# A change to a kernel

A Trainium2 kernel in raw Bass. Each change is traced through the code before it is run; then its result is given, and at the end why.

## The inputs

From the reference program:

~~~python
D_MODEL = 1024
BATCH = 1
SEQ = 128
DEPTH = 1
DEC_BATCH = 1
DEC_SEQ = 1024
PAST_LEN = 256
GRID_W = 64
A_HEADS = 4
A_HEAD_DIM = 64
A_WIDTH = A_HEADS * A_HEAD_DIM
CHUNK = 128
POOL_WINDOWS = (2, 4, 8, 16)
POOL_GROUP = 64
B_WIDTH = len(POOL_WINDOWS) * POOL_GROUP
C_HEADS = 8
QK_NOPE = 64
QK_ROPE = 32
V_DIM = 64
Q_LORA = 384
KV_LORA = 256
C_WIDTH = C_HEADS * V_DIM
MIX_WIDTH = A_WIDTH + B_WIDTH + C_WIDTH
ROPE_AXIS = QK_ROPE // 2
ROPE_THETA = 10000.0
Q_BLOCK = 128
ATTN_SCALE = (QK_NOPE + QK_ROPE) ** -0.5
OFF_U = 0
OFF_V = OFF_U + A_WIDTH
OFF_P = OFF_V + A_WIDTH
OFF_CQ = OFF_P + B_WIDTH
OFF_CKV = OFF_CQ + Q_LORA
OFF_KR = OFF_CKV + KV_LORA
PROJ_COLS = OFF_KR + QK_ROPE
N_EXPERTS = 16
EXPERT_FF = 1024
EC_CAPACITY = 2
NORM_EPS = 1e-6
kernel_name = "hybrid_diffusion_ec_mla_step"
_drawn_inputs = setup_inputs
def setup_inputs(seed: int = 0) -> dict:
    key = jax.random.key(seed)
    ks = jax.random.split(key, 26)
    f32 = jnp.float32
    def nrm(k, shape, scale):
        return jax.random.normal(k, shape, f32) * scale
    return {
        "x_prompt": nrm(ks[0], (BATCH, SEQ, D_MODEL), 1.0),
        "x_sample": nrm(ks[1], (DEC_BATCH, DEC_SEQ, D_MODEL), 1.0),
        "cache_ckv": nrm(ks[2], (DEC_BATCH, DEPTH, PAST_LEN, KV_LORA), 1.0),
        "cache_krope": nrm(ks[3], (DEC_BATCH, DEPTH, PAST_LEN, QK_ROPE), 1.0),
        "c": nrm(ks[4], (DEC_BATCH, D_MODEL), 1.0),
        "c_ctx": nrm(ks[5], (D_MODEL,), 1.0),
        "w_ada": nrm(ks[6], (DEPTH, D_MODEL, 6 * D_MODEL), 0.5 * D_MODEL ** -0.5),
        "b_ada": nrm(ks[7], (DEPTH, 6 * D_MODEL), 0.01),
        "norm1_g": 1.0 + nrm(ks[8], (DEPTH, D_MODEL), 0.05),
        "norm2_g": 1.0 + nrm(ks[9], (DEPTH, D_MODEL), 0.05),
        "w_in": nrm(ks[10], (DEPTH, D_MODEL, PROJ_COLS), D_MODEL ** -0.5),
        "w_s": nrm(ks[11], (DEPTH, A_HEADS, CHUNK, CHUNK), CHUNK ** -0.5),
        "b_s": 1.0 + nrm(ks[12], (DEPTH, A_HEADS, CHUNK), 0.1),
        "w_pool": nrm(ks[13], (DEPTH, len(POOL_WINDOWS), POOL_GROUP, POOL_GROUP), POOL_GROUP ** -0.5),
        "pool_scale": 1.0 + nrm(ks[14], (DEPTH, B_WIDTH), 0.1),
        "q_norm_g": 1.0 + nrm(ks[15], (DEPTH, Q_LORA), 0.05),
        "w_qb": nrm(ks[16], (DEPTH, Q_LORA, C_HEADS * (QK_NOPE + QK_ROPE)), Q_LORA ** -0.5),
        "kv_norm_g": 1.0 + nrm(ks[17], (DEPTH, KV_LORA), 0.05),
        "w_kvb": nrm(ks[18], (DEPTH, KV_LORA, C_HEADS * (QK_NOPE + V_DIM)), KV_LORA ** -0.5),
        "w_out": nrm(ks[19], (DEPTH, MIX_WIDTH, D_MODEL), MIX_WIDTH ** -0.5),
        "w_router": nrm(ks[20], (DEPTH, D_MODEL, N_EXPERTS), D_MODEL ** -0.5),
        "w_e1": nrm(ks[21], (DEPTH, N_EXPERTS, D_MODEL, EXPERT_FF), D_MODEL ** -0.5),
        "w_e3": nrm(ks[22], (DEPTH, N_EXPERTS, D_MODEL, EXPERT_FF), D_MODEL ** -0.5),
        "w_e2": nrm(ks[23], (DEPTH, N_EXPERTS, EXPERT_FF, D_MODEL), EXPERT_FF ** -0.5),
        "final_norm_g": 1.0 + nrm(ks[24], (D_MODEL,), 0.05),
    }
def setup_inputs(seed=0):
    import zlib
    import numpy as np
    out = dict(_drawn_inputs(seed))
    spreads = {}
    factors = {'cache_ckv': 8.0,
     'cache_krope': 8.0,
     'b_ada': 4.416,
     'norm2_g': 5.258,
     'b_s': 4.629,
     'pool_scale': 4.017,
     'q_norm_g': 8.0}
    for name, (base, spread) in spreads.items():
        noise = np.random.default_rng([zlib.crc32(name.encode()), seed]).standard_normal(out[name].shape)
        drawn = base * np.exp(spread * noise) if base else spread * noise
        out[name] = __import__('jax').numpy.asarray(drawn.astype(out[name].dtype))
    for name, factor in factors.items():
        out[name] = (out[name] * factor).astype(out[name].dtype)
    return out
~~~

## The kernel

This version passes the check below. Parts that the changes do not touch are left out, as marked.

~~~python
from contextlib import ExitStack
import numpy as np
import concourse.bass as bass
from concourse import mybir
ALU = mybir.AluOpType
ACT = mybir.ActivationFunctionType
F32 = mybir.dt.float32
U32 = mybir.dt.uint32
AX_X = mybir.AxisListType.X
P = 128
D = 1024
KD = D // P
NS, NPR = 1024, 128
T = NS + NPR
NT = T // P
GROUPS = [(0, 512), (512, 512), (1024, 128)]
GTILES = [range(0, 4), range(4, 8), range(8, 9)]
PAST = 256
KEYS = NS + PAST
ALLK = KEYS + NPR
HEADS, NOPE, ROPE, VD = 8, 64, 32, 64
QK = NOPE + ROPE
QL, KVL = 384, 256
SCALE = float(QK) ** -0.5
OFF_V, OFF_P, OFF_CQ, OFF_CKV, OFF_KR, COLS = 256, 512, 768, 1152, 1408, 1440
NE, FF = 16, 1024
CAPS, CAPP = 2 * NS // NE, 2 * NPR // NE
CAP = CAPS + CAPP
EPS = 1e-6
PAD = 8
# ... lines 31 to 36 stand in the diff
    inv = np.zeros((P, 2, FLAT), np.float32)
    for g, w in enumerate((2, 4, 8, 16)):
        left, right = w // 2, w - 1 - w // 2
        for n, at in ((NS, FLAT_AT[0]), (NPR, FLAT_AT[2])):
# ... lines 41 to 53 left out
    q_rope = np.concatenate([np.ones((NOPE, T), np.float32), cos, sin])
    k_rope = np.concatenate([sin, sin, cos, cos])
    return {
        "eye_ones": eye_ones,
# ... lines 58 to 63 stand in the diff
    jobs += [("h", g, k, "DA"[k % 2]) for g in range(3) for k in range(KD)]
    jobs += [("ada", 0, "D"), ("mod", 0, "D")]
# ... lines 66 to 79 left out
    jobs += [("pool", m, g, "A") for m in range(2) for g in range(3)]
    jobs += [("cache_c", "D"), ("cache_r", "D"), ("new", "D")]
# ... lines 82 to 88 stand in the diff
    OUT = [sum(j[-1] == JOBS[n][-1] for j in JOBS[:n + 1]) for n in range(len(JOBS))]
    ctx = ExitStack()
    with ctx:
        def sb(name, shape, dt=F32):
            return ctx.enter_context(nc.sbuf_tensor(name, shape, dt))
        def sem(name):
            return ctx.enter_context(nc.semaphore(name))
        ps = ctx.enter_context(nc.psum_tensor("ps", [P, 8, 512], F32))
        bank = [ps[:, b, :] for b in range(8)]
# ... lines 98 to 100 left out
        creg = sb("creg", [P, 2 * ALLK])
        def view(region, at, *dims):
            n = int(np.prod(dims))
            v = region[:, at:at + n]
            if len(dims) == 2:
                return v.rearrange("p (a b) -> p a b", a=dims[0])
            if len(dims) == 3:
                return v.rearrange("p (a b c) -> p a b c", a=dims[0], b=dims[1])
            return v
# ... lines 110 to 123 left out
        x_again = [view(wreg, 16384 + s * D, D) for s in range(2)]
        x2 = [view(wreg, 18432 + s * D, D) for s in range(2)]
        x2n = [view(wreg, 20480 + s * D, D) for s in range(2)]
# ... lines 127 to 135 left out
        h2T = hT
# ... lines 137 to 140 left out
        mixT = view(mreg, 0, KD, T)
# ... lines 142 to 151 left out
        b_rows = view(creg, 0, 3, 512)
        ckvT = view(creg, 0, 2, ALLK)
        aff = view(creg, 0, T)
# ... lines 155 to 163 stand in the diff
        vT = sb("vT", [P, V_ROWS])
        cond = sb("cond", [P, KD, 32])
        modT = sb("modT", [P, 2, 48])
        gain1 = sb("gain1", [P, 2, KD])
        gain2 = sb("gain2", [P, 2, KD])
        g1_rows = sb("g1_rows", [P, 2, D])
# ... lines 170 to 174 left out
        w_pool_sb = sb("w_pool_sb", [P, 2, P])
        w_r = sb("w_r", [P, KD, NE])
        rt = sb("rt", [P, 2, 512])
# ... lines 178 to 184 stand in the diff
        idx_gp = [sb(f"idx_gp{s}", [P, 1], U32) for s in range(2)]
        idx_s = sb("idx_s", [P, 1], U32)
        idx_sp = sb("idx_sp", [P, 1], U32)
        ss_x, rs_x, rx = stat[:, 0:9], stat[:, 9:18], stat[:, 18:27]
        a_max, a_neg, a_sum, a_rec = (stat[:, 28 + 4 * s:32 + 4 * s] for s in range(4))
        ss2, rs2 = stat[:, 44:46], stat[:, 46:48]
# ... lines 191 to 204 left out
        cond_ok, gain_ok = sem("cond_ok"), sem("gain_ok")
# ... lines 206 to 212 left out
        w_out_in = sem("w_out_in")
        wq_in, wkv_in, wq_ok = sem("wq_in"), sem("wkv_in"), sem("wq_ok")
        proj_mm, q_out, k_out, v_out = sem("proj_mm"), sem("q_out"), sem("k_out"), sem("v_out")
        s_mm, max_ok, neg_ok, exp_ok, rec_ok, norm_ok = (sem(s) for s in (
            "s_mm", "max_ok", "neg_ok", "exp_ok", "rec_ok", "norm_ok"))
        t_mm, t_out, pv_mm, pv_out = (sem(s) for s in ("t_mm", "t_out", "pv_mm", "pv_out"))
        xa_in = [sem(f"xa_in{s}") for s in range(2)]
        x2_st = [sem(f"x2_st{s}") for s in range(2)]
# ... lines 221 to 229 stand in the diff
        idx_ok, sidx_ok = sem("idx_ok"), sem("sidx_ok")
        rows_in = [sem(f"rows_in{s}") for s in range(2)]
        rows_p_in = [sem(f"rows_p_in{s}") for s in range(2)]
        h_mm, silu_ok, hid_ok, y_mm, y_out, tr_mm, tr_out = (sem(s) for s in (
# ... lines 234 to 240 left out
        def evicted(eng, n):
            eng.wait_ge(out_d if JOBS[n][-1] == "D" else out_a, OUT[n])
# ... lines 243 to 249 left out
        def _(sp):
            sp.dma_start(const[:], eye_ones).then_inc(const_in, 16)
# ... lines 252 to 266 left out
            for r in range(3):
                for g in range(4):
                    at = r * 2048 + g * 512
# ... lines 270 to 299 left out
            def head_weights(i):
                sp.dma_start(wq_raw, w_qb[0, :, i * 2 * QK:(i + 1) * 2 * QK].rearrange(
                    "(k p) f -> p k f", p=P)).then_inc(wq_in, 16)
                for k in range(2):
                    for part in range(2):
                        src = w_kvb[0, k * P:(k + 1) * P, i * 2 * P:(i + 1) * 2 * P]
                        src = src.rearrange("p (j c e) -> p j c e", j=2, c=2)[:, :, part, :]
                        sp.dma_start(wkv[:, k, part, :].rearrange("p (j e) -> p j e", j=2), src).then_inc(wkv_in, 16)
            head_weights(0)
            computed(sp, NUM[("pool", 1, 2)])
            sp.dma_start(w_out_sb, w_out[0].rearrange("(k p) f -> p k f", p=P)).then_inc(w_out_in, 16)
            for t in range(2):
                sp.dma_start(x_again[t], tok_rows(x_sample, x_prompt, t)).then_inc(xa_in[t], 16)
            evicted(sp, NUM[("new",)])
            sp.dma_start(new_ckv[0, 0], new_out[:, 0:KVL]).then_inc(new_st, 16)
            sp.dma_start(new_krope[0, 0], new_out[:, KVL:KVL + ROPE]).then_inc(new_st, 16)
            for i in range(1, 4):
# ... lines 317 to 322 stand in the diff
                sp.dma_start(w1[s], w_e1[0, 0, :, s * 512:(s + 1) * 512].rearrange(
                    "(k p) f -> p k f", p=P)).then_inc(w1_in[s], 16)
            for t in range(NT):
                s = t % 2
                sp.wait_ge(x2_ok, t + 1)
                sp.dma_start(x2_dram[t * P:(t + 1) * P, :], x2[s]).then_inc(x2_st[s], 16)
                if t + 2 < NT:
                    sp.dma_start(x_again[s], tok_rows(x_sample, x_prompt, t + 2)).then_inc(xa_in[s], 16)
                sp.wait_ge(x2n_ok, t + 1)
                sp.dma_start(xn_dram[t * P:(t + 1) * P, :], x2n[s]).then_inc(xn_st[s], 16)
            sp.wait_ge(o_mm, 2 * NT)
# ... lines 334 to 336 left out
            for s in range(2):
                sp.wait_ge(x2_st[s], 16 * (5 - s))
                sp.wait_ge(xn_st[s], 16 * (5 - s))
            sp.wait_ge(h2_mm, 2 * NT)
# ... lines 341 to 347 stand in the diff
                    sp.wait_ge(h_mm, e * 16 + 8 * s + 8)
                    sp.dma_start(w1[s], w_e1[0, bass.ds(e + 1, 1), :, s * 512:(s + 1) * 512].rearrange(
                        "e (k p) f -> p (e k) f", p=P)).then_inc(w1_in[s], 16)
                    sp.dma_start(w3[s], w_e3[0, bass.ds(e + 1, 1), :, s * 512:(s + 1) * 512].rearrange(
# ... lines 352 to 365 left out
        def _(pe):
            def project(n, w_at, m, g):
                g0, gn = GROUPS[g]
# ... lines 369 to 537 left out
            def attend(i, fill):
# ... lines 539 to 547 left out
                def weigh(t, half):
# ... lines 549 to 556 left out
                    for kt in tiles:
                        for j in range(2):
                            src = kt if t < NT - 1 else 0
# ... lines 560 to 586 left out
                    fill(n - 14)
# ... lines 588 to 608 stand in the diff
            with pe.Fori(0, 3) as i:
                attend(i, lambda x: queries(i + 1, x))
                keys_values(i + 1)
            attend(3, lambda x: out_proj(x) if x < 4 else None)
            def h2_turn(t):
# ... lines 614 to 662 stand in the diff
                    pe.wait_ge(rows_p_in[b], half * 16 + 16)
                if not (first and k < 2):
                    pe.wait_ge(tr_out, q - 1)
                o = bank[6 + k % 2]
                pe.transpose(o[:, 0:CAPS], x_rows[b][:, k * P:(k + 1) * P], ident)
                pe.transpose(o[:, CAPS:CAP], x_rows_p[b][0:CAPP, k * P:(k + 1) * P],
                             ident[0:CAPP, 0:CAPP]).then_inc(tr_mm, 1)
            def back(e, k, q):
                if k == 0:
                    pe.wait_ge(y_out, e * 8 + 8)
                pe.wait_ge(tr_out, q - 1)
                o = bank[6 + k % 2]
                pe.transpose(o[:, 0:P], yT[:, k, 0:CAPS], ident)
                pe.transpose(o[0:CAPP, P:2 * P], yT[:, k, CAPS:CAP], ident).then_inc(tr_mm, 1)
            def expert(half, b, first=False, final=False):
                e = half * 2 + b
                for f in range(8):
# ... lines 680 to 683 left out
                    for w, o, freed in ((w1, bank[f % 2], silu_ok), (w3, bank[2 + f % 2], hid_ok)):
                        if not (first and f < 2):
                            pe.wait_ge(freed, e * 8 + f - 1)
                        for k in range(KD):
                            if f == 0 and w is w1 and k in (0, KD - 1):
                                pe.wait_ge(tr_out, e * 16 + (8 if first else 0) - (k == 0))
# ... lines 690 to 694 left out
                for dm in range(8):
                    if not (first and dm < 2):
                        pe.wait_ge(y_out, e * 8 + dm - 1)
                    for f in range(8):
# ... lines 699 to 702 left out
                        mm = pe.matmul(bank[4 + dm % 2][:, 0:CAP], w2[f // 4][:, f % 4, dm * P:(dm + 1) * P],
                                       hidT[:, f, :], start=(f == 0), stop=(f == 7))
# ... lines 705 to 711 stand in the diff
            with pe.Fori(0, NE // 2 - 1) as i2:
# ... lines 713 to 718 left out
        def _(act):
# ... lines 720 to 730 left out
            act.activation(rs_x, rs_x, ACT.Sqrt).then_inc(sqrt_ok, 1)
            squares = 0
            for n, job in enumerate(JOBS):
                kind = job[0]
                o = bank[n % 8]
                if kind in ("ckv", "cq"):
                    g0, gn = GROUPS[job[2]]
                    src = ckvT if kind == "ckv" else cqT
                    at = g0 if job[2] < 2 or kind == "cq" else KEYS
# ... lines 740 to 775 left out
                elif kind == "pool":
                    g0, gn = GROUPS[job[2]]
                    a = act.activation(mixT[:, 2 + job[1], g0:g0 + gn], o[:, 0:gn], ACT.Copy,
                                       scale=vT[:, V_PS + job[1]:V_PS + job[1] + 1])
# ... lines 780 to 786 left out
            def attend(i):
                def turned(n, ch):
# ... lines 789 to 791 left out
                    act.activation(probT[:, 2 * (t % 2) + j, ch * 512:ch * 512 + w], bank[6][:, 0:w],
                                   ACT.Copy).then_inc(t_out, 1)
                for n in range(18):
# ... lines 795 to 803 left out
                    src = ps[:, s:s + 3, :].rearrange("p b f -> p (b f)")[:, 0:w]
                    act.activation(prob[n % 2][:, 0:w], src, ACT.Exp, bias=a_neg[:, n % 4:n % 4 + 1], scale=SCALE,
                                   accum_out=a_sum[:, n % 4:n % 4 + 1]).then_inc(exp_ok, 1)
# ... lines 807 to 811 left out
            with act.Fori(0, 3) as i:
                attend(i)
# ... lines 814 to 839 stand in the diff
                    if not (first and f < 2):
                        act.wait_ge(hid_ok, e * 8 + f - 1)
                    act.activation(silu_h[:, f % 2, :], bank[f % 2][:, 0:CAP], ACT.Silu).then_inc(silu_ok, 1)
                for dm in range(8):
                    act.wait_ge(y_mm, e * 8 + dm + 1)
                    for cnd, (a, z) in enumerate(((0, CAPS), (CAPS, CAP))):
                        ins = act.activation(yT[:, dm, a:z], bank[4 + dm % 2][:, a:z], ACT.Copy,
                                             scale=modT[:, cnd, 40 + dm:41 + dm])
                    ins.then_inc(y_out, 1)
# ... lines 849 to 851 left out
            for t in range(NT + 1):
                if t < NT:
# ... lines 854 to 856 left out
                    act.activation(fin_squares[t % 2], x_fin[t], ACT.Square, accum_out=ss_x[:, t:t + 1]).then_inc(fss_ok, 1)
                if t > 0:
                    act.wait_ge(fvar_ok, t)
                    act.activation(rs_x[:, t - 1:t], rs_x[:, t - 1:t], ACT.Sqrt).then_inc(fsqrt_ok, 1)
        @block.vector
        def _(dve):
# ... lines 863 to 870 left out
            def fold_wq(i):
                dve.wait_ge(wq_in, i * 16 + 16)
                for k in range(3):
# ... lines 874 to 876 left out
                    src = raw[:, :, NOPE:QK].rearrange("p j (b s e) -> p j b s e", b=2, s=2)
# ... lines 878 to 1018 left out
            def highest(i, n):
# ... lines 1020 to 1022 left out
                src = ps[:, s:s + 3, :].rearrange("p b f -> p (b f)")[:, 0:w]
# ... lines 1024 to 1032 left out
            def attend(i, more):
                def weighed(t):
                    dve.wait_ge(pv_mm, i * NT + t + 1)
                    dve.tensor_copy(mreg[:, bass.ds(i * T + 4 * T + t * P, P)], bank[7][:, 0:P]).then_inc(pv_out, 1)
                for n in range(18):
# ... lines 1038 to 1043 left out
                    dve.wait_ge(exp_ok, i * 18 + n + 1)
                    dve.reciprocal(a_rec[:, r:r + 1], a_sum[:, r:r + 1]).then_inc(rec_ok, 1)
                    dve.wait_ge(rec_ok, i * 18 + n + 1)
                    dve.tensor_scalar(prob[n % 2][:, 0:w], prob[n % 2][:, 0:w], a_rec[:, r:r + 1], None,
                                      ALU.mult).then_inc(norm_ok, 1)
# ... lines 1049 to 1057 left out
            keys_values(0)
            with dve.Fori(0, 3) as i:
# ... lines 1060 to 1136 stand in the diff
                    ins = dve.tensor_scalar(xsT[b][:, k, a:z], bank[6 + k % 2][:, a:z], gain2[:, cnd, k:k + 1],
                                            modT[:, cnd, 24 + k:25 + k], ALU.mult, ALU.add)
                ins.then_inc(tr_out, 1)
            def back(e, b, k, q, first=False):
                if k == 0 and not first:
                    dve.wait_ge(added, (e - 1) * 16)
                    dve.wait_ge(added_p, (e - 1) * 16)
# ... lines 1144 to 1152 stand in the diff
                    dve.wait_ge(h_mm, e * 16 + 2 * f + 2)
                    dve.tensor_tensor(hidT[:, f, :], bank[2 + f % 2][:, 0:CAP], silu_h[:, f % 2, :],
                                      ALU.mult).then_inc(hid_ok, 1)
# ... lines 1156 to 1172 left out
            for t in range(NT + 1):
# ... lines 1174 to 1177 left out
                if t > 0:
# ... lines 1179 to 1181 left out
                    dve.scalar_tensor_tensor(out=x_fin[t - 1], in0=x_fin[t - 1], scalar=rx[:, t - 1:t], in1=final_row,
                                             op0=ALU.mult, op1=ALU.mult).then_inc(fin_ok, 1)
        @block.gpsimd
        def _(pool):
            steps = [0]
            def then(ins):
                steps[0] += 1
                ins.then_inc(pool_step, 1)
# ... lines 1190 to 1193 left out
            for m in range(2):
# ... lines 1195 to 1201 left out
                if m == 1:
                    then(pool.tensor_tensor(a[:, 4:FLAT - 4], b[:, 2:FLAT - 6], b[:, 6:FLAT - 2], ALU.add))
                    then(pool.tensor_tensor(b[64:, 8:FLAT - 8], a[64:, 4:FLAT - 12], a[64:, 12:FLAT - 4], ALU.add))
                then(pool.tensor_tensor(a[0:64, :], a[0:64, :], inv_sb[0:64, m, :], ALU.mult))
                then(pool.tensor_tensor(a[64:, :], b[64:, :], inv_sb[64:, m, :], ALU.mult))
# ... lines 1207 to 1212 stand in the diff
                pool.tensor_copy(idx_g[b][:], pick_s[:, e:e + 1])
                pool.tensor_copy(idx_gp[b][0:CAPP, :], pick_p[0:CAPP, e:e + 1]).then_inc(idx_ok, 1)
# ... lines 1215 to 1221 left out
            def scatter(e, b, ready):
                pool.tensor_copy(idx_s[:], pick_s[:, e:e + 1])
                pool.tensor_copy(idx_sp[0:CAPP, :], pick_p[0:CAPP, e:e + 1]).then_inc(sidx_ok, 1)
                pool.wait_ge(sidx_ok, e + 1)
                pool.wait_ge(tr_out, ready)
                pool.indirect_dma_start(out=x2_dram, out_offset=bass.IndirectOffsetOnAxis(ap=idx_s[:], axis=0),
                                        in_=y_rows[b], in_offset=None, compute_op=ALU.add).then_inc(added, 16)
                pool.indirect_dma_start(out=x2_dram,
                                        out_offset=bass.IndirectOffsetOnAxis(ap=idx_sp[0:CAPP, :], axis=0),
                                        in_=y_rows_p[b][0:CAPP, :], in_offset=None,
# ... lines 1232 to 1238 stand in the diff
            gather(0, 0, later=False)
            gather(1, 1, later=False)
# ... lines 1241 to 1243 left out
                scatter(e, e % 2, min(e * 16 + 24, NE * 16))
Q_BANK = (1, 2, 4, 5, 0, 3)
# ... lines 1246 to 1257 stand in the diff
        'w_e1', 'w_e3', 'w_e2', 'final_norm_g']
_OUTS = [(1, NPR, D), (1, NS, D), (1, 1, NPR, KVL), (1, 1, NPR, ROPE)]
# ... lines 1260 to 1273 left out
~~~

## The check

Each version is built for the chip and then run in the instruction-level simulator with its race detector on. The run must end, and the outputs must be finite and agree with the reference within bounds. A version can fail by a data race, a semaphore race, a deadlock, NaN or inf, wrong values, a read of memory that it has not written, or a refusal by the build. The simulator fills memory that was never written with NaN and refuses most reads of bytes that still belong to an earlier tile.

## Change 1, to the kernel above

~~~diff
--- before.py
+++ after.py
@@ -31,6 +31,8 @@
 FLAT = NS + NPR + 4 * PAD
 FLAT_AT = [PAD, PAD + 512, NS + 3 * PAD]
 RING = 6
+R_TILES = (range(0, 5), range(5, 8), range(8, 9))
+PICKED = T + 1124
 V_N1, V_N2, V_C, V_PS, V_QN, V_KN, V_ROWS = 0, 8, 16, 32, 34, 37, 39
 def tables():
     eye_ones = np.concatenate([np.eye(P), np.ones((P, P))], 1).astype(np.float32)
@@ -58,6 +60,7 @@
         "inv_count": inv.reshape(P, 2 * FLAT),
         "q_rope": q_rope,
         "k_rope": k_rope,
+        "flip": np.ascontiguousarray(np.eye(P, dtype=np.float32)[::-1]),
     }
 def plan_jobs():
     jobs = [("vecs", "D"), ("w_s", "D")]
@@ -82,7 +85,7 @@
     return jobs
 def build(nc, x_prompt, x_sample, cache_ckv, cache_krope, c, c_ctx, w_ada, b_ada, norm1_g, norm2_g,
           w_in, w_s, b_s, w_pool, pool_scale, q_norm_g, w_qb, kv_norm_g, w_kvb, w_out, w_router,
-          w_e1, w_e3, w_e2, final_norm_g, eye_ones, inv_count, q_rope, k_rope,
+          w_e1, w_e3, w_e2, final_norm_g, eye_ones, inv_count, q_rope, k_rope, flip,
           y_prompt, y_sample, new_ckv, new_krope):
     JOBS = plan_jobs()
     NUM = {j[:-1]: n for n, j in enumerate(JOBS)}
@@ -155,9 +158,15 @@
         logit = view(creg, T, NT, NE)
         prob_e = view(creg, T + 144, NT, NE)
         r_stat = view(creg, T + 288, 4, NT)
-        top_val = view(creg, T + 324, CAP)
-        top_idx_f = view(creg, T + 468, CAP)
-        picked = view(creg, T + 612, 4, NE)
+        merge_mask = view(creg, T, CAPS)
+        merge_diff = view(creg, T + 144, CAPS)
+        list_val = view(creg, T + 324, 2 * CAPS)
+        list_idx_f = view(creg, T + 580, 2 * CAPS)
+        top_val = view(creg, T + 836, CAP)
+        top_idx_f = view(creg, T + 980, CAP)
+        picked = view(creg, PICKED, 4, NE)
+        list_turned = view(creg, PICKED + 64, 2 * NE)
+        flip_sb = view(creg, PICKED + 96, P)
         const = sb("const", [P, 2 * P])
         ident, ones = const[:, 0:P], const[:, P:2 * P]
         vecs = sb("vecs", [P, P])
@@ -178,7 +187,7 @@
         mod_rows = rt[:, 0, :]
         w_rot = sb("w_rot", [P, KD, ROPE])
         stat = sb("stat", [P, 48])
-        top_idx = sb("top_idx", [NE, CAP], U32)
+        list_idx = sb("list_idx", [NE, CAPS + CAP], U32)
         pick_s = sb("pick_s", [P, NE], U32)
         pick_p = sb("pick_p", [P, NE], U32)
         idx_g = [sb(f"idx_g{s}", [P, 1], U32) for s in range(2)]
@@ -221,9 +230,11 @@
         xn_st = [sem(f"xn_st{s}") for s in range(2)]
         o_mm, o_out, x2_ok, ss2_ok, var2_ok, sqrt2_ok, rec2_ok, x2n_ok = (sem(s) for s in (
             "o_mm", "o_out", "x2_ok", "ss2_ok", "var2_ok", "sqrt2_ok", "rec2_ok", "x2n_ok"))
-        h2_mm, h2_out_a, h2_out_d, lg_mm, lg_out = (sem(s) for s in (
-            "h2_mm", "h2_out_a", "h2_out_d", "lg_mm", "lg_out"))
-        r_mm, r_step, r_exp = sem("r_mm"), sem("r_step"), sem("r_exp")
+        h2_mm, h2_out, lg_mm, lg_out = (sem(s) for s in ("h2_mm", "h2_out", "lg_mm", "lg_out"))
+        tok_mm, shift_ok, r_exp, prob_ok, back_mm, aff_out = (sem(s) for s in (
+            "tok_mm", "shift_ok", "r_exp", "prob_ok", "back_mm", "aff_out"))
+        flip_in, list_ok, flip_mm, turned_ok, merged, picks_mm, picks_ok, r_step = (sem(s) for s in (
+            "flip_in", "list_ok", "flip_mm", "turned_ok", "merged", "picks_mm", "picks_ok", "r_step"))
         w1_in = [sem(f"w1_in{s}") for s in range(2)]
         w3_in = [sem(f"w3_in{s}") for s in range(2)]
         w2_in = [sem(f"w2_in{s}") for s in range(2)]
@@ -317,6 +328,8 @@
                 sp.wait_ge(wq_ok, i)
                 sp.wait_ge(proj_mm, i * 12)
                 head_weights(i)
+            sp.wait_ge(proj_mm, 48)
+            sp.dma_start(flip_sb, flip).then_inc(flip_in, 16)
             sp.wait_ge(pv_mm, 4 * NT)
             sp.wait_ge(new_st, 32)
             for s in range(2):
@@ -341,7 +354,7 @@
             for s in range(2):
                 sp.dma_start(w2[s], w_e2[0, 0, s * 512:(s + 1) * 512, :].rearrange(
                     "(k p) f -> p k f", p=P)).then_inc(w2_in[s], 16)
-            sp.wait_ge(lg_mm, 3)
+            sp.wait_ge(lg_mm, NT)
             sp.dma_start(final_row, final_norm_g.rearrange("(a d) -> a d", a=1).to_broadcast([P, D])).then_inc(frow_in, 16)
             with sp.Fori(0, NE - 1) as e:
                 for s in range(2):
@@ -588,21 +601,25 @@
                 weigh(8, 0)
                 fill(4)
                 fill(5)
-            def out_proj(x):
+            def out_proj(x, ks=range(KD)):
                 t, hf = divmod(x, 2)
-                if x == 0:
-                    pe.wait_ge(w_out_in, 16)
-                    evicted(pe, NUM[("pool", 1, 2)])
-                if hf == 0:
-                    pe.wait_ge(pv_out, 3 * NT + t + 1)
-                if x >= 4:
-                    pe.wait_ge(o_out, x - 3)
-                elif x >= 2:
-                    pe.wait_ge(exp_ok, 69 + x)
-                for k in range(KD):
-                    mm = pe.matmul(bank[O_BANK[x % 4]], mixT[:, k, t * P:(t + 1) * P],
+                if ks[0] == 0:
+                    if x == 0:
+                        pe.wait_ge(w_out_in, 16)
+                        evicted(pe, NUM[("pool", 1, 2)])
+                    if hf == 0:
+                        pe.wait_ge(pv_out, 3 * NT + t + 1)
+                    if x >= 6:
+                        pe.wait_ge(o_out, x - 1)
+                    elif x >= 4:
+                        pe.wait_ge(o_out, x - 3)
+                    elif x >= 2:
+                        pe.wait_ge(exp_ok, 69 + x)
+                for k in ks:
+                    mm = pe.matmul(bank[o_bank(x)], mixT[:, k, t * P:(t + 1) * P],
                                    w_out_sb[:, k, hf * 512:(hf + 1) * 512], start=(k == 0), stop=(k == KD - 1))
-                mm.then_inc(o_mm, 1)
+                if k == KD - 1:
+                    mm.then_inc(o_mm, 1)
             for x in range(6):
                 queries(0, x)
             keys_values(0)
@@ -614,49 +631,85 @@
                 pe.wait_ge(x2n_ok, t + 1)
                 for hf in range(2):
                     if t >= 1:
-                        pe.wait_ge(h2_out_d if hf else h2_out_a, t)
+                        pe.wait_ge(h2_out, 2 * t - 1 + hf)
                     for a in range(4):
                         kk = 4 * hf + a
                         mm = pe.transpose(bank[4 + hf][:, a * P:(a + 1) * P], x2n[t % 2][:, kk * P:(kk + 1) * P], ident)
                     mm.then_inc(h2_mm, 1)
-            def logits(g):
-                g0, gn = GROUPS[g]
-                pe.wait_ge(h2_out_a, GTILES[g][-1] + 1)
-                pe.wait_ge(h2_out_d, GTILES[g][-1] + 1)
-                if g:
-                    pe.wait_ge(lg_out, g)
-                else:
+            def logits(t):
+                pe.wait_ge(h2_out, 2 * t + 2)
+                if t == 0:
                     pe.wait_ge(w_r_in, 16)
                     pe.wait_ge(t_out, 4 * 50)
+                else:
+                    pe.wait_ge(lg_out, t)
                 for k in range(KD):
-                    mm = pe.matmul(bank[6][0:NE, 0:gn], w_r[:, k, :], h2T[:, k, g0:g0 + gn],
-                                   start=(k == 0), stop=(k == KD - 1))
+                    mm = pe.matmul(bank[6][0:NE, 0:P], w_r[:, k, :],
+                                   h2T[:, k, t * P:(t + 1) * P], start=(k == 0), stop=(k == KD - 1))
                 mm.then_inc(lg_mm, 1)
-            for t in range(2, NT):
+            def by_token(g):
+                pe.wait_ge(lg_out, R_TILES[g][-1] + 1)
+                for t in R_TILES[g]:
+                    mm = pe.transpose(bank[7][:, t * NE:(t + 1) * NE], aff[0:NE, t * P:(t + 1) * P], ident[0:NE, 0:NE])
+                mm.then_inc(tok_mm, 1)
+            def by_expert(g):
+                pe.wait_ge(prob_ok, g + 1)
+                if g:
+                    pe.wait_ge(aff_out, 1)
+                for a, t in enumerate(R_TILES[g]):
+                    o = bank[3] if g == 2 or a == 4 else bank[0]
+                    mm = pe.transpose(o[0:NE, (a % 4) * P:(a % 4 + 1) * P], prob_e[:, t, :], ident)
+                mm.then_inc(back_mm, 1)
+            for t in range(2, 8):
                 out_proj(2 * t)
                 if t == 3:
                     h2_turn(1)
-                out_proj(2 * t + 1)
-                h2_turn(0 if t == 2 else t - 1)
-                if t == 5:
-                    logits(0)
-            h2_turn(NT - 1)
-            logits(1)
-            logits(2)
-            pe.wait_ge(lg_out, 3)
-            for t in range(NT):
-                mm = pe.transpose(bank[7][:, t * NE:(t + 1) * NE], aff[0:NE, t * P:(t + 1) * P], ident[0:NE, 0:NE])
-            mm.then_inc(r_mm, 1)
-            pe.wait_ge(r_step, R_PROB)
-            for t in range(NT):
-                mm = pe.transpose(bank[t // 4][0:NE, (t % 4) * P:(t % 4 + 1) * P], prob_e[:, t, :], ident)
-            mm.then_inc(r_mm, 1)
-            pe.wait_ge(r_step, R_TOP)
+                if t >= 3:
+                    logits(t - 2 if t > 3 else 0)
+                if t == 3:
+                    out_proj(7)
+                    h2_turn(2)
+                    logits(1)
+                elif t == 6:
+                    out_proj(13, range(0, 4))
+                    by_token(0)
+                    out_proj(13, range(4, KD))
+                    h2_turn(5)
+                else:
+                    out_proj(2 * t + 1)
+                    h2_turn(0 if t == 2 else t - 1)
+                if t == 6:
+                    by_expert(0)
+            out_proj(16)
+            logits(6)
+            h2_turn(7)
+            out_proj(17, range(0, 4))
+            logits(7)
+            out_proj(17, range(4, 5))
+            by_token(1)
+            out_proj(17, range(5, KD))
+            by_expert(1)
+            h2_turn(8)
+            logits(8)
+            by_token(2)
+            by_expert(2)
+            pe.wait_ge(list_ok, 1)
+            pe.wait_ge(aff_out, 3)
+            for a, x in enumerate((list_val, list_idx_f)):
+                mm = pe.transpose(bank[3][:, P + a * NE:P + (a + 1) * NE], x[0:NE, 0:CAPS], ident[0:NE, 0:NE])
+            mm.then_inc(flip_mm, 1)
+            pe.wait_ge(flip_in, 16)
+            pe.wait_ge(turned_ok, 1)
+            for a in range(2):
+                mm = pe.matmul(bank[3][0:NE, (2 + a) * P:(3 + a) * P], list_turned[:, a * NE:(a + 1) * NE], flip_sb,
+                               start=True, stop=True)
+            mm.then_inc(flip_mm, 1)
+            pe.wait_ge(merged, 1)
             pe.transpose(bank[4][:, 0:NE], top_val[0:NE, 0:CAPS], ident[0:NE, 0:NE])
             pe.transpose(bank[4][:, NE:2 * NE], top_idx_f[0:NE, 0:CAPS], ident[0:NE, 0:NE])
             pe.transpose(bank[4][0:CAPP, 2 * NE:3 * NE], top_val[0:NE, CAPS:CAP], ident[0:NE, 0:NE])
             pe.transpose(bank[4][0:CAPP, 3 * NE:4 * NE], top_idx_f[0:NE, CAPS:CAP],
-                         ident[0:NE, 0:NE]).then_inc(r_mm, 1)
+                         ident[0:NE, 0:NE]).then_inc(picks_mm, 1)
             def gathered(half, b, k, q, first=False):
                 if k == 0:
                     pe.wait_ge(rows_in[b], half * 16 + 16)
@@ -705,7 +758,7 @@
                     mm.then_inc(y_mm, 1)
                     if not final:
                         gathered(half + b, 1 - b, dm, e * 16 + 8 + dm)
-            pe.wait_ge(r_step, R_PICK)
+            pe.wait_ge(picks_ok, 1)
             for k in range(KD):
                 gathered(0, 0, k, k, first=True)
             expert(0, 0, first=True)
@@ -814,26 +867,39 @@
                 keys_out(i + 1)
             attend(3)
             def h2_evict(t):
-                act.wait_ge(h2_mm, 2 * t + 1)
                 cnd = t // 8
-                for a in range(4):
-                    ins = act.activation(h2T[:, a, t * P:(t + 1) * P], bank[4][:, a * P:(a + 1) * P], ACT.Identity,
-                                         bias=modT[:, cnd, 24 + a:25 + a], scale=gain2[:, cnd, a:a + 1])
-                ins.then_inc(h2_out_a, 1)
+                for hf in range(2):
+                    act.wait_ge(h2_mm, 2 * t + 1 + hf)
+                    for a in range(4):
+                        kk = 4 * hf + a
+                        ins = act.activation(h2T[:, kk, t * P:(t + 1) * P], bank[4 + hf][:, a * P:(a + 1) * P],
+                                             ACT.Identity, bias=modT[:, cnd, 24 + kk:25 + kk],
+                                             scale=gain2[:, cnd, kk:kk + 1])
+                    ins.then_inc(h2_out, 1)
+            def router_exp(g):
+                a, z = R_TILES[g][0], R_TILES[g][-1] + 1
+                act.wait_ge(shift_ok, g + 1)
+                act.activation(prob_e[:, a:z, :], logit[:, a:z, :], ACT.Exp).then_inc(r_exp, 1)
             act.wait_ge(gain_ok, 2)
             for t in range(NT):
+                s = t % 2
+                if t == 6:
+                    router_exp(0)
+                for x in range(3) if t == 3 else range(t - 1, t) if t > 3 else ():
+                    h2_evict(x)
+                if t == 8:
+                    router_exp(1)
                 act.wait_ge(x2_ok, t + 1)
                 if t >= 2:
-                    act.wait_ge(xn_st[t % 2], 16 * (t // 2))
+                    act.wait_ge(xn_st[s], 16 * (t // 2))
                     act.wait_ge(h2_mm, 2 * (t - 1))
-                act.activation(x2n[t % 2], x2[t % 2], ACT.Square, accum_out=ss2[:, t % 2:t % 2 + 1]).then_inc(ss2_ok, 1)
+                act.activation(x2n[s], x2[s], ACT.Square, accum_out=ss2[:, s:s + 1]).then_inc(ss2_ok, 1)
                 act.wait_ge(var2_ok, t + 1)
-                act.activation(rs2[:, t % 2:t % 2 + 1], ss2[:, t % 2:t % 2 + 1], ACT.Sqrt).then_inc(sqrt2_ok, 1)
-                if t >= 1:
-                    h2_evict(t - 1)
-            h2_evict(NT - 1)
-            act.wait_ge(r_step, R_SHIFT)
-            act.activation(prob_e, logit, ACT.Exp).then_inc(r_exp, 1)
+                act.activation(rs2[:, s:s + 1], ss2[:, s:s + 1], ACT.Sqrt).then_inc(sqrt2_ok, 1)
+                act.wait_ge(rec2_ok, t + 1)
+                act.activation(x2n[s], x2[s], ACT.Copy, scale=rs2[:, s:s + 1]).then_inc(x2n_ok, 1)
+            h2_evict(8)
+            router_exp(2)
             def expert(e, first=False):
                 for f in range(8):
                     act.wait_ge(h_mm, e * 16 + 2 * f + 1)
@@ -1060,77 +1126,132 @@
                 attend(i, True)
                 keys_values(i + 1)
             attend(3, False)
-            def h2_evict(t):
-                dve.wait_ge(h2_mm, 2 * t + 2)
-                cnd = t // 8
-                for a in range(4):
-                    kk = 4 + a
-                    ins = dve.tensor_scalar(h2T[:, kk, t * P:(t + 1) * P], bank[5][:, a * P:(a + 1) * P],
-                                            gain2[:, cnd, kk:kk + 1], modT[:, cnd, 24 + kk:25 + kk], ALU.mult, ALU.add)
-                ins.then_inc(h2_out_d, 1)
-            def logits_out(g):
-                g0, gn = GROUPS[g]
-                dve.wait_ge(lg_mm, g + 1)
-                dve.tensor_copy(aff[0:NE, g0:g0 + gn], bank[6][0:NE, 0:gn]).then_inc(lg_out, 1)
-            dve.wait_ge(gain_ok, 2)
-            for t in range(NT):
-                s, cnd = t % 2, t // 8
-                if t >= 2:
+            def o_evict(x):
+                t, hf = divmod(x, 2)
+                s = t % 2
+                if hf == 0 and t >= 2:
                     dve.wait_ge(x2_st[s], 16 * (t // 2))
-                    dve.wait_ge(ss2_ok, t - 1)
-                for hf in range(2):
-                    x = 2 * t + hf
-                    dve.wait_ge(o_mm, x + 1)
-                    dve.tensor_tensor(x2[s][:, hf * 512:(hf + 1) * 512], bank[O_BANK[x % 4]],
-                                      g1_rows[:, cnd, hf * 512:(hf + 1) * 512], ALU.mult).then_inc(o_out, 1)
-                dve.wait_ge(o_out, 2 * t + 2)
-                dve.wait_ge(xa_in[s], 16 * (t // 2 + 1))
-                dve.tensor_tensor(x2[s], x2[s], x_again[s], ALU.add).then_inc(x2_ok, 1)
+                    dve.wait_ge(x2n_ok, t - 1)
+                dve.wait_ge(o_mm, x + 1)
+                dve.tensor_tensor(x2[s][:, hf * 512:(hf + 1) * 512], bank[o_bank(x)],
+                                  g1_rows[:, t // 8, hf * 512:(hf + 1) * 512], ALU.mult).then_inc(o_out, 1)
+            def norm2(t):
+                s = t % 2
                 dve.wait_ge(ss2_ok, t + 1)
                 dve.tensor_scalar(ss2[:, s:s + 1], ss2[:, s:s + 1], 1.0 / D, EPS, ALU.mult, ALU.add).then_inc(var2_ok, 1)
                 dve.wait_ge(sqrt2_ok, t + 1)
                 dve.reciprocal(rs2[:, s:s + 1], rs2[:, s:s + 1]).then_inc(rec2_ok, 1)
-                dve.wait_ge(rec2_ok, t + 1)
-                dve.tensor_scalar(x2n[s], x2[s], rs2[:, s:s + 1], None, ALU.mult).then_inc(x2n_ok, 1)
-                if t >= 1:
-                    h2_evict(t - 1)
-                if t == 5:
-                    logits_out(0)
-            h2_evict(NT - 1)
-            logits_out(1)
-            logits_out(2)
+            def logits_out(t):
+                dve.wait_ge(lg_mm, t + 1)
+                dve.tensor_copy(aff[0:NE, t * P:(t + 1) * P], bank[6][0:NE, 0:P]).then_inc(lg_out, 1)
             done = [0]
             def routed(ins):
                 done[0] += 1
                 ins.then_inc(r_step, 1)
                 dve.wait_ge(r_step, done[0])
-            dve.wait_ge(r_mm, 1)
-            routed(dve.tensor_copy(logit.rearrange("p t e -> p (t e)"), bank[7][:, 0:NT * NE]))
-            routed(dve.tensor_reduce(r_stat[:, 0, :], logit, AX_X, ALU.max))
-            routed(dve.tensor_tensor(logit, logit, r_stat[:, 0, :].unsqueeze(2).to_broadcast([P, NT, NE]), ALU.subtract))
-            assert done[0] == R_SHIFT
-            dve.wait_ge(r_exp, 1)
-            routed(dve.tensor_reduce(r_stat[:, 1, :], prob_e, AX_X, ALU.add))
-            routed(dve.reciprocal(r_stat[:, 2, :], r_stat[:, 1, :]))
-            routed(dve.tensor_tensor(prob_e, prob_e, r_stat[:, 2, :].unsqueeze(2).to_broadcast([P, NT, NE]), ALU.mult))
-            assert done[0] == R_PROB
-            dve.wait_ge(r_mm, 2)
-            routed(dve.tensor_copy(aff[0:NE, :], ps[0:NE, 0:3, :].rearrange("p b f -> p (b f)")[:, 0:T]))
-            for cnd, (a, z, at, cap) in enumerate(((0, NS, 0, CAPS), (NS, T, CAPS, CAPP))):
-                for r in range(cap // 8):
-                    v = top_val[0:NE, at + 8 * r:at + 8 * r + 8]
+            def shifted(g):
+                a, z = R_TILES[g][0], R_TILES[g][-1] + 1
+                dve.wait_ge(tok_mm, g + 1)
+                routed(dve.tensor_copy(logit[:, a:z, :].rearrange("p t e -> p (t e)"), bank[7][:, a * NE:z * NE]))
+                routed(dve.tensor_reduce(r_stat[:, 0, a:z], logit[:, a:z, :], AX_X, ALU.max))
+                dve.tensor_tensor(logit[:, a:z, :], logit[:, a:z, :],
+                                  r_stat[:, 0, a:z].unsqueeze(2).to_broadcast([P, z - a, NE]),
+                                  ALU.subtract).then_inc(shift_ok, 1)
+            def normalised(g):
+                a, z = R_TILES[g][0], R_TILES[g][-1] + 1
+                dve.wait_ge(r_exp, g + 1)
+                routed(dve.tensor_reduce(r_stat[:, 1, a:z], prob_e[:, a:z, :], AX_X, ALU.add))
+                routed(dve.reciprocal(r_stat[:, 2, a:z], r_stat[:, 1, a:z]))
+                dve.tensor_tensor(prob_e[:, a:z, :], prob_e[:, a:z, :],
+                                  r_stat[:, 2, a:z].unsqueeze(2).to_broadcast([P, z - a, NE]),
+                                  ALU.mult).then_inc(prob_ok, 1)
+            def probs_out(g):
+                a = R_TILES[g][0] * P
+                n = len(R_TILES[g]) * P
+                dve.wait_ge(back_mm, g + 1)
+                first = bank[3] if g == 2 else bank[0]
+                ins = dve.tensor_copy(aff[0:NE, a:a + min(n, 512)], first[0:NE, 0:min(n, 512)])
+                if n > 512:
+                    ins = dve.tensor_copy(aff[0:NE, a + 512:a + n], bank[3][0:NE, 0:n - 512])
+                ins.then_inc(aff_out, 1)
+                dve.wait_ge(aff_out, g + 1)
+            def pick(g, rounds):
+                a, z = R_TILES[g][0] * P, (R_TILES[g][-1] + 1) * P
+                vals = top_val[0:NE, CAPS:CAP] if g == 2 else list_val[0:NE, g * CAPS:(g + 1) * CAPS]
+                cap = CAPP if g == 2 else CAPS
+                for r in rounds:
+                    v = vals[:, 8 * r:8 * r + 8]
+                    at = g * CAPS + 8 * r
                     routed(dve.max(v, aff[0:NE, a:z]))
-                    dve.max_index(top_idx[:, at + 8 * r:at + 8 * r + 8], v, aff[0:NE, a:z])
-                    routed(dve.match_replace(aff[0:NE, a:z], v, aff[0:NE, a:z], -1.0))
-            routed(dve.tensor_copy(top_idx_f[0:NE, :], top_idx[:]))
-            routed(dve.tensor_scalar(top_idx_f[0:NE, CAPS:CAP], top_idx_f[0:NE, CAPS:CAP], float(NS), None, ALU.add))
-            assert done[0] == R_TOP
-            dve.wait_ge(r_mm, 3)
+                    ins = dve.max_index(list_idx[:, at:at + 8], v, aff[0:NE, a:z])
+                    if r < cap // 8 - 1:
+                        ins = dve.match_replace(aff[0:NE, a:z], v, aff[0:NE, a:z], -1.0)
+                    routed(ins)
+            dve.wait_ge(gain_ok, 2)
+            for t in range(6):
+                o_evict(2 * t)
+                if t >= 3:
+                    logits_out(t - 2 if t > 3 else 0)
+                o_evict(2 * t + 1)
+                if t == 3:
+                    logits_out(1)
+                norm2(t)
+            o_evict(12)
+            logits_out(4)
+            shifted(0)
+            normalised(0)
+            o_evict(13)
+            norm2(6)
+            probs_out(0)
+            pick(0, range(0, 2))
+            o_evict(14)
+            logits_out(5)
+            pick(0, range(2, 6))
+            o_evict(15)
+            pick(0, range(6, 7))
+            norm2(7)
+            pick(0, range(7, 8))
+            o_evict(16)
+            logits_out(6)
+            pick(0, range(8, 10))
+            logits_out(7)
+            shifted(1)
+            normalised(1)
+            o_evict(17)
+            probs_out(1)
+            pick(0, range(10, 11))
+            norm2(8)
+            pick(0, range(11, 13))
+            logits_out(8)
+            shifted(2)
+            pick(0, range(13, 14))
+            normalised(2)
+            pick(0, range(14, 16))
+            dve.tensor_copy(list_idx_f[0:NE, 0:CAPS], list_idx[:, 0:CAPS]).then_inc(list_ok, 1)
+            probs_out(2)
+            pick(1, range(0, 8))
+            dve.wait_ge(flip_mm, 1)
+            dve.tensor_copy(list_turned, bank[3][:, P:P + 2 * NE]).then_inc(turned_ok, 1)
+            pick(2, range(0, 2))
+            pick(1, range(8, 16))
+            for out, src, base in ((list_idx_f[0:NE, CAPS:2 * CAPS], list_idx[:, CAPS:2 * CAPS], R_TILES[1][0] * P),
+                                   (top_idx_f[0:NE, CAPS:CAP], list_idx[:, 2 * CAPS:CAPS + CAP], NS)):
+                routed(dve.tensor_copy(out, src))
+                routed(dve.tensor_scalar(out, out, float(base), None, ALU.add))
+            dve.wait_ge(flip_mm, 2)
+            first_v, first_i = bank[3][0:NE, 2 * P:3 * P], bank[3][0:NE, 3 * P:4 * P]
+            last_v, last_i = list_val[0:NE, CAPS:2 * CAPS], list_idx_f[0:NE, CAPS:2 * CAPS]
+            mask, diff = merge_mask[0:NE, :], merge_diff[0:NE, :]
+            dve.tensor_tensor(mask, first_v, last_v, ALU.is_ge)
+            dve.tensor_tensor(top_val[0:NE, 0:CAPS], first_v, last_v, ALU.max)
+            routed(dve.tensor_tensor(diff, first_i, last_i, ALU.subtract))
+            routed(dve.tensor_tensor(diff, diff, mask, ALU.mult))
+            dve.tensor_tensor(top_idx_f[0:NE, 0:CAPS], diff, last_i, ALU.add).then_inc(merged, 1)
+            dve.wait_ge(picks_mm, 1)
             dve.tensor_copy(picked[:, 0, :], bank[4][:, 0:NE])
             dve.tensor_copy(picked[0:CAPP, 2, :], bank[4][0:CAPP, 2 * NE:3 * NE])
             dve.tensor_copy(pick_s[:], bank[4][:, NE:2 * NE])
-            routed(dve.tensor_copy(pick_p[0:CAPP, :], bank[4][0:CAPP, 3 * NE:4 * NE]))
-            assert done[0] == R_PICK
+            dve.tensor_copy(pick_p[0:CAPP, :], bank[4][0:CAPP, 3 * NE:4 * NE]).then_inc(picks_ok, 1)
             def gathered(b, k, q):
                 dve.wait_ge(tr_mm, q + 1)
                 for cnd, (a, z) in enumerate(((0, CAPS), (CAPS, CAP))):
@@ -1144,9 +1265,9 @@
                 dve.wait_ge(tr_mm, q + 1)
                 o = bank[6 + k % 2]
                 dve.tensor_scalar(y_rows[b][:, k * P:(k + 1) * P], o[:, 0:P],
-                                  creg[:, bass.ds(T + 612 + e, 1)], None, ALU.mult)
+                                  creg[:, bass.ds(PICKED + e, 1)], None, ALU.mult)
                 dve.tensor_scalar(y_rows_p[b][0:CAPP, k * P:(k + 1) * P], o[0:CAPP, P:2 * P],
-                                  creg[0:CAPP, bass.ds(T + 612 + 2 * NE + e, 1)], None, ALU.mult).then_inc(tr_out, 1)
+                                  creg[0:CAPP, bass.ds(PICKED + 2 * NE + e, 1)], None, ALU.mult).then_inc(tr_out, 1)
             def expert(e, b, first=False, unscattered=False, final=False):
                 for f in range(8):
                     dve.wait_ge(silu_ok, e * 8 + f + 1)
@@ -1207,6 +1328,10 @@
                 pool.tensor_tensor(a, a, p, ALU.subtract).then_inc(diff_ok, 1)
             computed(pool, NUM[("kr", 2)])
             pool.memset(cache_r, 0.0).then_inc(crope_zero, 1)
+            for t in range(NT):
+                pool.wait_ge(o_out, 2 * t + 2)
+                pool.wait_ge(xa_in[t % 2], 16 * (t // 2 + 1))
+                pool.tensor_tensor(x2[t % 2], x2[t % 2], x_again[t % 2], ALU.add).then_inc(x2_ok, 1)
             def gather(e, b, later=True):
                 if later:
                     pool.wait_ge(h_mm, (e - 2) * 16 + 1)
@@ -1232,7 +1357,7 @@
                                         compute_op=ALU.add).then_inc(added_p, 16)
                 pool.wait_ge(added, (e + 1) * 16)
                 pool.wait_ge(added_p, (e + 1) * 16)
-            pool.wait_ge(r_step, R_PICK)
+            pool.wait_ge(picks_ok, 1)
             for s in range(2):
                 pool.wait_ge(xn_st[s], 16 * (5 - s))
                 pool.wait_ge(x2_st[s], 16 * (5 - s))
@@ -1246,12 +1371,10 @@
 K_GROUPS = ((0, 512), (512, 512), (1024, 384))
 V_BANK, V_TILES = (5, 3, 4), (4, 4, 3)
 CHUNK_TILES = (4, 4, 2)
-O_BANK = (1, 2, 0, 3)
+def o_bank(x):
+    return (1, 2, 0, 3)[x] if x < 4 else 1 + x % 2
 def turns_before(n, ch):
     return 3 * n + ch if n < 16 else 32 + n
-R_SHIFT, R_PROB = 3, 6
-R_TOP = R_PROB + 1 + 2 * (CAP // 8) + 2
-R_PICK = R_TOP + 1
 LAST_SQ = {2 * g + 1: ("sskv", g) for g in range(3)} | {6 + 3 * g + 2: ("ssq", g) for g in range(3)}
 _INS = ['x_prompt', 'x_sample', 'cache_ckv', 'cache_krope', 'c', 'c_ctx', 'w_ada', 'b_ada', 'norm1_g', 'norm2_g',
         'w_in', 'w_s', 'b_s', 'w_pool', 'pool_scale', 'q_norm_g', 'w_qb', 'kv_norm_g', 'w_kvb', 'w_out', 'w_router',
~~~

### Trace

Step 1, the hunks.
- Constants: R_TILES (5, 3 and 1 tiles), PICKED = 1152 + 1124 = 2276, and a new input `flip`.
- creg views: merge_mask, merge_diff, two lists, top_val, top_idx_f, picked, list_turned, flip_sb. `list_idx` is [16, 272].
- Semaphores: h2_out replaces a pair, and r_mm is split into many.
- SP: a flip load after `proj_mm, 48`; final_row waits for `lg_mm, NT`.
- PE: out_proj takes `ks` and o_bank, logits run per tile, then by_token, by_expert and a flip.
- ACT: all h2 evictions, the x2n scaling, three exps.
- DVE: o_evict, norm2, split routing, picks, merge.
- Pool: the x2 residual add. PICKED offsets in `back`; picks_ok replaces R_PICK.

Step 2, creg layout. With T = 1152: logit 1152–1296, prob_e 1296–1440, r_stat 1440–1476, list_val 1476–1732, list_idx_f 1732–1988, top_val 1988–2132, top_idx_f 2132–2276, picked 2276–2340, list_turned 2340–2372, flip_sb 2372–2500. creg has 2816 columns. The only overlaps are merge_mask on logit and merge_diff on prob_e. DVE writes them after `wait_ge(r_exp, 3)` (ACT's last read of logit) and `back_mm, 3` (PE's last read of prob_e). They are clear.

Step 3, the flip load lands inside ckvT (0–2816). Could PE still read ckvT? head_weights(i) waits for `proj_mm, i * 12`, so each head pair gives 12 and 48 covers keys_values(3), the last projection. The bodies of queries and keys_values are left out; the printed counts agree. PE reads flip_sb only after `flip_in, 16`.

Step 4, out_proj banks. x = 0..3 use 1, 2, 0, 3; later x use 1 + x % 2. x = 4 (bank 1) waits o_out 1, the eviction of x = 0; x = 5 waits o_out 2. x = 6 waits 5, the eviction of x = 4; x = 17 waits 16, that of x = 15. Split groups: 13 is in bank 2 with by_token(0) in bank 7 between; 17 is in bank 2 while logits(7) uses bank 6 and by_token(1) bank 7. A start flag clears has_written over its own bank only, as the Trainium skill's PSUM page states, so the open sums keep accumulating. `if k == KD - 1` increments o_mm once per x.

Step 5, banks 0 and 3. by_expert(0) waits prob_ok 1; DVE issued that after o_evict(2) and o_evict(3), in its FIFO. Tile 4 goes to bank 3, columns 0–128. by_expert(1) overwrites bank 0 after aff_out 1, by_expert(2) bank 3 likewise. The flip transposes wait aff_out 3, and the flip matmuls into columns 256–512 wait turned_ok. No PE write meets a DVE read.

Step 6, banks 6, 7, 4 and 5. logits(t) waits lg_out t. by_token(0) writes bank 7 after lg_out 5, which follows DVE's attention evictions in FIFO order. by_token(1) comes after by_expert(0), whose prob_ok 1 follows the bank 7 copy of shifted(0); by_token(2) follows prob_ok 2. h2_turn(t) waits h2_out 2t−1 and 2t, exactly the two halves of tile t−1. The picks use bank 4 after h2_out 18.

Step 7, deadlock, first turns. DVE t = 0..2: norm2(t) needs ss2_ok from ACT, which needs x2_ok from Pool, which needs o_out 2t+2; all are already issued. ACT t = 2 waits h2_mm 2, and h2_turn(0) comes after out_proj(5), which needs only o_out 2.
t = 3: PE runs out_proj(6), h2_turn(1), logits(0), out_proj(7), h2_turn(2), logits(1). ACT runs h2_evict(0), (1), (2) before its square. h2_turn(1) needs h2_out 2, logits(0) needs 2, h2_turn(2) needs 4, logits(1) needs h2_out 4 and lg_out 1. DVE runs o_evict(6), logits_out(0), o_evict(7), logits_out(1), norm2(3). No cycle.

Step 8, middle turn t = 6. ACT's first act is router_exp(0), needing shift_ok 1. PE: out_proj(12), logits(4) (h2_out 10, given by ACT at t = 5), half of 13 (o_out 12), by_token(0) (lg_out 5). DVE: o_evict(12), logits_out(4), shifted(0); exp follows, then normalised(0). h2_turn(5) needs x2n_ok 6 and feeds h2_evict(5), so ACT reaches the square for norm2(6). by_expert(0) gives back_mm 1 for probs_out(0). It moves on.

Step 9, the end. logits_out(7) needs logits(7), which needs h2_out 16; ACT t = 8 does h2_evict(7) before router_exp(1). by_token(1) needs lg_out 8, then shifted(1), exp and normalised(1) follow; out_proj(17) finishes without prob_ok, so o_evict(17) and then Pool's x2_ok 9 come. norm2(8), h2_turn(8), h2_evict(8), logits(8), logits_out(8), shifted(2), router_exp(2), by_expert(2) close in turn. list_ok precedes probs_out(2), and PE waits for both; flip_mm 1, turned_ok, flip_mm 2, merged and picks_ok each have their producer earlier.

Step 10, the x2 pipeline. Pool adds after o_out 2t+2 and xa_in; SP reloads x_again after x2_ok. Does o_evict(2t) overwrite x2 while ACT reads it? It waits `x2n_ok, t - 1`, ACT's scaling of tile t−2, and the x2_st store. ACT's Copy waits rec2_ok, which chains from its own Square, so the x2n rewrite is ordered; the older x2n is held by xn_st and `h2_mm, 2 * (t - 1)`. Pool touches SBUF only.

Step 11, the picks. Each list holds the top 128 in descending order: 16 rounds of 8 over 640 and 384 columns. Only the final match_replace is dropped. Rounds of list 0 interleave with logits_out(5..8), which write columns from 640 up. Every round ends in `routed`, so same-engine reads wait.

Step 12, the merge. out[e, j] = sum over r of list[r, e]·flip[r, j] = list[127−j, e]. The maximum of a reversed and an unreversed sorted list is the top 128 of the union. Index: (first − last)·mask + last. List 1 gets base 640, the prompt base 1024. Each merge op has one PSUM input, so VectorE's one-PSUM limit holds. `mask` is read after a later op's `routed` wait. The order of chosen tokens changes, but value and index move together.

Step 13, after routing. `back` reads PICKED + e and PICKED + 2·NE + e, matching picked rows 0 and 2; DVE reaches it only after tr_mm, whose PE waited picks_ok. gathered's banks 6 and 7 were emptied before merged. `flip` is appended last both in the tables and in the signature; the code passing them is left out. list_idx grows by 512 bytes per partition, a small growth.

Step 14, weighing. No fault was found. The riskiest access is the flip load into ckvT's bytes, closed by `sp.wait_ge(proj_mm, 48)`; next is merge_diff over prob_e, closed by `back_mm`. The forecast is a pass, the remaining doubt lying in the unseen lines.

Verdict before the run: it passes the check (chance of passing: 84 in 100).

### Result

The version passed the check.

## Why change 1 passed

A near version failed with a data race:

~~~text
PsumBankConflict: PSUM bank conflict (core 0): PE WRITE(ps) and the earlier DVE READ(ps) both use PSUM bank 6, partitions 0-31, and nothing orders them: the earlier instruction is DVE instruction #535 and engine PE is only synchronized with DVE instructions through #533.
Prior Instruction I-5840 : DVE TensorCopy wait:S[lg_mm]>=1 out=[dt.float32@creg_set:[[2816, 16], [1, 128]]] in=[dt.float32@ps_set+3072:[[4096, 16], [1, 128]]]  update:S[lg_out]++1
[cut]
~~~

From that version to this one:

~~~diff
--- before.py
+++ after.py
@@ -642,8 +642,8 @@
                     pe.wait_ge(w_r_in, 16)
                     pe.wait_ge(t_out, 4 * 50)
-                if t >= 4:
-                    pe.wait_ge(lg_out, t - 3)
+                else:
+                    pe.wait_ge(lg_out, t)
                 for k in range(KD):
-                    mm = pe.matmul(bank[6][0:NE, (t % 4) * P:(t % 4 + 1) * P], w_r[:, k, :],
+                    mm = pe.matmul(bank[6][0:NE, 0:P], w_r[:, k, :],
                                    h2T[:, k, t * P:(t + 1) * P], start=(k == 0), stop=(k == KD - 1))
                 mm.then_inc(lg_mm, 1)
@@ -695,4 +695,5 @@
             by_expert(2)
             pe.wait_ge(list_ok, 1)
+            pe.wait_ge(aff_out, 3)
             for a, x in enumerate((list_val, list_idx_f)):
                 mm = pe.transpose(bank[3][:, P + a * NE:P + (a + 1) * NE], x[0:NE, 0:CAPS], ident[0:NE, 0:NE])
@@ -885,9 +886,6 @@
                 if t == 6:
                     router_exp(0)
-                if t == 3:
-                    h2_evict(0)
-                    h2_evict(1)
-                elif t > 3:
-                    h2_evict(t - 1)
+                for x in range(3) if t == 3 else range(t - 1, t) if t > 3 else ():
+                    h2_evict(x)
                 if t == 8:
                     router_exp(1)
@@ -1146,5 +1144,5 @@
             def logits_out(t):
                 dve.wait_ge(lg_mm, t + 1)
-                dve.tensor_copy(aff[0:NE, t * P:(t + 1) * P], bank[6][0:NE, (t % 4) * P:(t % 4 + 1) * P]).then_inc(lg_out, 1)
+                dve.tensor_copy(aff[0:NE, t * P:(t + 1) * P], bank[6][0:NE, 0:P]).then_inc(lg_out, 1)
             done = [0]
             def routed(ins):
~~~

The easiest place to break was PSUM bank 6, which every per-tile logits group shares with its eviction. In this version `logits(t)` waits `pe.wait_ge(lg_out, t)` for each t after 0, so PE writes `bank[6][0:NE, 0:P]` only once DVE's `tensor_copy` of tile t-1 has completed.

The near version gave four tiles separate columns, `(t % 4) * P`, and waited only from t = 4, with `lg_out, t - 3`. Its message names a DVE TensorCopy that waits `S[lg_mm]>=1`, reads bank 6 at 128 columns and increments `lg_out`: the eviction of tile 0. A PE write to bank 6 was not ordered after it. The PE instruction is cut from the message; it is likely the matmul of `logits(1)`, which had no wait on `lg_out`.

The rule comes from the message and the PSUM skill page: accesses by two engines conflict by bank and 32-partition quadrant, so disjoint columns do not help. The same change added `pe.wait_ge(aff_out, 3)` before the flip transposes into bank 3, whose lower columns `probs_out(2)` reads; that conflict was not run on its own. It also added `h2_evict(2)`, which the near version's ACT loop skipped; the message does not report that separate fault.

On a chip. No chip run of this version is shown, and a pass in the simulator leaves that open.

The trace in hindsight. The forecast was right. Step 6 decided it with "logits(t) waits lg_out t", and step 5 closed bank 3 with "The flip transposes wait aff_out 3". Step 12's "Each merge op has one PSUM input" is false for the last two of the five, which read SBUF only; the limit of one still holds. Step 5's "by_expert(1) overwrites bank 0 after aff_out 1, by_expert(2) bank 3 likewise" is true: the code waits `aff_out, 1` for both, and that suffices, because `probs_out(0)` is the only earlier read of bank 3 by that path: tiles 5 to 7 of R_TILES[1] all go to bank 0. The result settles the doubts about unseen lines in steps 3 and 13 for the simulator only; step 3 rested on left-out bodies for the count of 12 per head pair.

To carry over. When one large PSUM group is split into per-tile groups evicted by another engine, check that each PE write into a bank waits for the previous eviction from that bank, even when the columns differ.
